# A change to a kernel

A Trainium2 kernel in raw Bass for eight cores. Each change is traced through the code before it is run; then its result is given, and at the end why.

## The inputs

From the reference program:

~~~python
D_MODEL = 1024
BATCH = 32
SEQ = 2048
DEPTH = 1
DEC_BATCH = 32
DEC_SEQ = 16
PAST_LEN = 2048
CHUNK = 64
LRU_WIDTH = D_MODEL // 2
ATTN_WIDTH = D_MODEL - LRU_WIDTH
HEAD_DIM = 64
N_HEADS = ATTN_WIDTH // HEAD_DIM
N_LRU_BLOCKS = 8
LRU_BLOCK = LRU_WIDTH // N_LRU_BLOCKS
CONV_WIDTH = 4
LRU_C = 8.0
LEFT_CHUNKS = 8
BAND = (LEFT_CHUNKS + 1) * CHUNK
MAX_REL = 128
D_FF = ((8 * D_MODEL // 3 + 255) // 256) * 256
IN_COLS = 2 * LRU_WIDTH + 3 * ATTN_WIDTH
EPS = 1e-6
CACHE_ROWS = min(LEFT_CHUNKS * CHUNK, PAST_LEN)
def setup_inputs(seed: int = 0) -> dict:
    key = jax.random.key(seed)
    ks = jax.random.split(key, 24)
    f32 = jnp.float32
    def nrm(k, shape, s):
        return s * jax.random.normal(k, shape, f32)
    u = jax.random.uniform(ks[14], (DEPTH, LRU_WIDTH), f32, 0.9, 0.999)
    s = u ** (1.0 / LRU_C)
    lam = jnp.log(s) - jnp.log1p(-s)
    return {
        'x_prompt': nrm(ks[0], (BATCH, SEQ, D_MODEL), 1.0),
        'x_sample': nrm(ks[1], (DEC_BATCH, DEC_SEQ, D_MODEL), 1.0),
        'state_conv': nrm(ks[2], (DEPTH, DEC_BATCH, CONV_WIDTH - 1, LRU_WIDTH), 1.0),
        'state_lru': nrm(ks[3], (DEPTH, DEC_BATCH, LRU_WIDTH), 0.5),
        'cache_k': nrm(ks[4], (DEPTH, DEC_BATCH, CACHE_ROWS, N_HEADS, HEAD_DIM), 1.0),
        'cache_v': nrm(ks[5], (DEPTH, DEC_BATCH, CACHE_ROWS, N_HEADS, HEAD_DIM), 1.0),
        'norm_mix': 1.0 + nrm(ks[6], (DEPTH, D_MODEL), 0.05),
        'w_in': nrm(ks[7], (DEPTH, D_MODEL, IN_COLS), D_MODEL ** -0.5),
        'conv_w': nrm(ks[8], (DEPTH, CONV_WIDTH, LRU_WIDTH), CONV_WIDTH ** -0.5),
        'conv_b': nrm(ks[9], (DEPTH, LRU_WIDTH), 0.02),
        'lru_wa': nrm(ks[10], (DEPTH, N_LRU_BLOCKS, LRU_BLOCK, LRU_BLOCK), LRU_BLOCK ** -0.5),
        'lru_ba': nrm(ks[11], (DEPTH, LRU_WIDTH), 0.02),
        'lru_wx': nrm(ks[12], (DEPTH, N_LRU_BLOCKS, LRU_BLOCK, LRU_BLOCK), LRU_BLOCK ** -0.5),
        'lru_bx': nrm(ks[13], (DEPTH, LRU_WIDTH), 0.02),
        'lru_lambda': lam,
        'rel_bias': nrm(ks[15], (DEPTH, N_HEADS, 2 * MAX_REL + 1), 0.1),
        'norm_lru_out': 1.0 + nrm(ks[16], (DEPTH, LRU_WIDTH), 0.05),
        'norm_attn_out': 1.0 + nrm(ks[17], (DEPTH, ATTN_WIDTH), 0.05),
        'w_out': nrm(ks[18], (DEPTH, D_MODEL, D_MODEL), D_MODEL ** -0.5),
        'norm_ffn': 1.0 + nrm(ks[19], (DEPTH, D_MODEL), 0.05),
        'w_gate': nrm(ks[20], (DEPTH, D_MODEL, D_FF), D_MODEL ** -0.5),
        'w_up': nrm(ks[21], (DEPTH, D_MODEL, D_FF), D_MODEL ** -0.5),
        'w_down': nrm(ks[22], (DEPTH, D_FF, D_MODEL), D_FF ** -0.5),
        'norm_final': 1.0 + nrm(ks[23], (D_MODEL,), 0.05),
    }
~~~

## The kernel

This version passes the check below. Parts that the changes do not touch are left out, as marked.

~~~python
import numpy as np
from contextlib import ExitStack
import concourse.bass as bass
import concourse.mybir as mybir
from concourse.bass_utils import run_bass_kernel_spmd
F32 = mybir.dt.float32
BF16 = mybir.dt.bfloat16
AF = mybir.ActivationFunctionType
ALU = mybir.AluOpType
D = 1024
LW = 512
DFF = 2816
# ... lines 13 to 28 left out
NSLOTS = 66
NCAST = 14
SS1, R1, SS2, R2, SS3, R3, SSA, SL0, RL, SCA = (0, 4, 8, 12, 16, 20, 24, 28, 32, 36)
# ... lines 32 to 34 left out
def tiles_of(NSEQ, SEQ, NS, DSEQ):
    NT = SEQ // 512
    tiles = []
    for s in range(NSEQ):
        for t in range(NT):
            tiles.append(dict(kind="p", s=s, t=t, nb=4, nr=128, ntok=512, nseg=1, L=512, last=(t == NT - 1),
                              row0=s * SEQ + t * 512, woff=(t % 2) * 512, vblk=[(4 * t + b) % 8 for b in range(4)]))
    tiles.append(dict(kind="s", s=0, t=0, nb=1, nr=NS * DSEQ, ntok=NS * DSEQ, nseg=NS, L=DSEQ, last=True, row0=0,
                      woff=512, vblk=[4]))
    return tiles
def casts_of(late_k):
    gu = [(g, i) for i in range(NF // 2) for g in "gu"]
    order = [("in", i) for i in (0, 2, 1, 3, 4, 5, 6, 7)] + [("v", 0), ("v", 1)] + [("out", i) for i in range(4)]
    ks, dn = [("k", 0), ("k", 1)], [("dn", half, i) for half in range(2) for i in range(6)]
    return order + (gu + dn + ks if late_k else gu[:16] + ks + gu[16:] + dn)
# ... lines 50 to 65 left out
def rounds_of(T, NS):
    us = units_of(T, NS)
    if T["kind"] == "s":
        return [[i, i + 1] for i in range(0, len(us), 2)] + [[]]
    out = []
    for i, (m, hg, kb, fst, lst) in enumerate(us):
        if fst or len(out[-1]) == 3:
            out.append([])
        out[-1].append(i)
    return out + [[]]
def plan_of(T, NS):
    plan = [[] for _ in range(NSLOTS)]
    def put(s, *step):
        plan[s].append(step)
# ... lines 80 to 86 stand in the diff
    for b in range(T["nb"]):
        put(34 + b if prompt else 24, "v", b)
# ... lines 89 to 96 stand in the diff
        for sq in range(NS):
            for half in range(2):
                put(25 + 7 * sq + half, "ckx", sq, half)
                put(26 + 7 * sq + half, "ck", sq, half)
            for i in range(4):
                put((28, 30, 31, 32)[i] + 7 * sq, "att", 4 * sq + i)
            put(29 + 7 * sq, "cv", sq, 0)
            put(30 + 7 * sq, "cv", sq, 1)
        put(54, "att", 4 * NS)
        put(55, "att", 4 * NS + 1)
        put(56, "sqA", 0)
    l = 0 if prompt else 10
    for pr in range(2):
        for q in range(2):
            c = 2 * pr + q
            put(l + (19, 29)[pr] + q, "conv", c)
            put(l + (21, 31)[pr] + q, "ucb", c)
            put(l + (21, 28)[pr] + q, "gelA", c)
            put(l + (23, 30)[pr] + q, "gelB", c)
# ... lines 116 to 122 stand in the diff
        put(18, "state")
    for b in range(T["nb"]):
        s = 39 + 4 * b if prompt else 56
        put(s, "sca", b)
        put(s + 1, "yab", b)
        put(s + 2, "tA", b)
        put(s + 3, "o", b, 0)
        put(s + 4 if prompt else s + 3, "o", b, 1)
# ... lines 131 to 136 stand in the diff
    dt = lambda n, s, k="ExternalInput", d=F32: nc.dram_tensor(n, s, d, kind=k).ap()
    xp = dt("x_prompt", [NSEQ * SEQ, D])
    xs = dt("x_sample", [NS * DSEQ, D])
    state_conv = dt("state_conv", [NS, 3, LW])
# ... lines 141 to 173 left out
    ext = dt("ext", [8, 400], "Internal")
    tiles = tiles_of(NSEQ, SEQ, NS, DSEQ)
    J = len(tiles)
    BLK, UN, GRP, KV, LAST = [0], [0], [0], [0], [0]
    for T in tiles:
# ... lines 179 to 190 left out
    fturn, mturn, mpos, xturn, fn, mn, mlast = {}, {}, {}, {}, [0] * 4, [0] * 3, 0
# ... lines 192 to 201 left out
    xload_at = {}
    for p in range(J + 2):
        for s in range(NSLOTS):
            now += 1
            if p >= 2 and s < tiles[p - 2]["nb"]:
                xturn["n3", p - 2, s] = len(xturn)
            if p < J and 5 <= s < 5 + tiles[p]["nb"]:
                xload_at[p, s - 5] = now
            if 1 <= p <= J:
# ... lines 211 to 215 left out
                else:
                    if ck[2] == 0:
                        for b in range(tiles[j]["nb"]):
                            take_f(("d", j, ck[1], b), b)
                    if ck[2] % 2 == 0:
                        i = ck[2] // 2
                        f_loads.append([(j, "dn", ck[1], i), 10 * j + 5 * ck[1] + i + 1 if i < 5 else
                                        ("d", j, ck[1], tiles[j]["nb"] - 1), now + (1 if i < 5 else 0)])
            for step in mix(p, s):
                nbank = 3 if tiles[p]["kind"] == "p" else 2
                kind, a = step[0], step[1:]
                if kind in ("t1", "t2", "tA", "in", "v", "k", "ssl", "o", "ck"):
# ... lines 228 to 231 left out
                elif kind == "att":
                    for i in rounds[p][a[0]]:
                        take_m(("s", p, i), nbank)
                if kind in ("sq1", "sq2"):
                    xturn["t" + kind[2], p, a[0]] = len(xturn)
                if kind == "ckx":
                    xturn["ck", p, a[0], a[1]] = len(xturn)
                if kind == "in" and a[0] % 2 == 0:
                    m_loads.append([(p, "in", a[0] // 2), ("in", p, a[0] + 1)])
                if kind in ("v", "k") and a[0] == 0:
                    for half in range(2):
                        m_loads.append([(p, kind, half), (kind, p, tiles[p]["nb"] - 1)])
                if kind == "o" and a == (0, 0):
                    for half in range(4):
                        m_loads.append([(p, "out", half), ("o", p, tiles[p]["nb"] - 1, 1)])
    xorder = list(xturn)
    casts = casts_of(SEQ >= 1536)
    cast_no = {key: i for i, key in enumerate(casts)}
    cast_at = cast_slots(len(casts))
    castpos = lambda key: NSLOTS * cast_at[cast_no[key]][0] + cast_at[cast_no[key]][1] + 9
    fslot = {l[0]: i for i, l in enumerate(f_loads)}
    mslot = {l[0]: i for i, l in enumerate(m_loads)}
# ... lines 254 to 260 stand in the diff
        for half in range(2):
            order += [(slot0 + (28 + 7 * (sq - 1) + half if sq else 10), 2, half, ("ck", sq, half)),
                      (slot0 + (31 + 7 * (sq - 1) + half if sq else 10), 3, half, ("cv", sq, half))]
    order = [o[3] for o in sorted(order, key=lambda o: o[:3])]
    with ExitStack() as es:
        sb = lambda n, s, d=F32: es.enter_context(nc.sbuf_tensor(n, s, d))
        sem = lambda n: es.enter_context(nc.semaphore(n))
        fw = sb("fw", [128, NFW, 2048], BF16)
        mw = sb("mw", [128, NMW, 2048], BF16)
        X = sb("X", [128, 2, 4, D])
# ... lines 271 to 284 left out
        xsb = sb("xsb", [128, 2, D], BF16)
# ... lines 286 to 289 left out
        gfin = sb("gfin", [128, D])
        gw = sb("gw", [128, 2, 4, 128], BF16)
        ident = sb("ident", [128, 128], BF16)
# ... lines 293 to 295 left out
        st = sb("st", [128, 96])
# ... lines 297 to 305 left out
        CB = lambda c: cst[:, 16 + c: 17 + c]
        HBA = lambda c: cst[:, 20 + c: 21 + c]
        HBX = lambda c: cst[:, 24 + c: 25 + c]
        C8 = lambda c: cst[:, 28 + c: 29 + c]
# ... lines 310 to 317 stand in the diff
        w_gu_r = {"g": w_gate.rearrange("(k p) c -> p k c", p=128), "u": w_up.rearrange("(k p) c -> p k c", p=128)}
        w_d_r = w_down.rearrange("(k p) c -> p k c", p=128)
        def scratch(key):
            kind, *i = key
# ... lines 322 to 346 left out
        identf, turnf = scr[:, 0, 0:128], scr[:, 0, 128:256]
        rows, cols = scr[0:64, 0, 256:384], scr[0:64, 0, 384:512]
        E8 = scr[0:8, 1, :]
        u_rows, u_misc, u_e8, u_cols, u_cst, u_gains = (sem("u_" + n) for n in ("rows", "misc", "e8", "cols", "cst", "gains"))
        u_clr, u_gst, u_id, u_half, u_lam, u_ext = (sem("u_" + n) for n in ("clr", "gst", "id", "half", "lam", "ext"))
# ... lines 352 to 354 left out
                     (norm_mix, 32), (norm_ffn, 40), (norm_lru_out, 48), (norm_attn_out, 52)]]
        def setup_sync(sp):
            for w, r in vectors[5:]:
                if r == 32:
# ... lines 359 to 365 stand in the diff
            for n in range(4):
                cast(g, n)
            g.memset(gst[:], 0.0).then_inc(u_gst, 1)
            g.memset(scr[:, 0, 0:256], 0.0).then_inc(u_id, 1)
            g.wait_ge(u_id, 1)
            g.affine_select(out=identf[:], in_=identf[:], pattern=[[-1, 128]], compare_op=ALU.not_equal, fill=1.0,
# ... lines 372 to 387 left out
        def setup_vector(v):
# ... lines 389 to 393 left out
            v.tensor_scalar(out=E8[:, 0:257], in0=E8[:, 0:257], scalar1=E8[:, 256:257], scalar2=8.0, op0=ALU.subtract,
                            op1=ALU.mult).then_inc(u_ext, 1)
# ... lines 396 to 398 left out
            for q in range(4):
                ch = slice(32 * q, 32 * q + 32)
                v.tensor_copy(out=gains[ch, :, :].rearrange("p g k -> p (g k)"), in_=cols[32:64, 32 * q:32 * q + 24]
                              ).then_inc(u_gains, 1)
                v.tensor_copy(out=cst[ch, 0:20], in_=cols[0:32, 32 * q:32 * q + 20])
                v.tensor_scalar(out=cst[ch, 20:28], in0=cols[0:32, 32 * q + 20:32 * q + 28], scalar1=0.5, scalar2=None,
# ... lines 405 to 411 stand in the diff
            v.tensor_scalar(out=cst[:, 32:36], in0=cst[:, 44:48], scalar1=-4.0, scalar2=None, op0=ALU.mult)
        def setup_scalar(a):
            a.dma_start(out=E8[:, 0:257], in_=rel_bias).then_inc(u_e8, 16)
            for w, r in vectors[:5]:
# ... lines 416 to 421 left out
            a.dma_start(out=gfin[:], in_=bass.AP(tensor=norm_final.tensor, offset=0, ap=[[0, 128], [1, D]])
                        ).then_inc(s_gfin, 16)
            a.wait_ge(u_cst, 4)
            a.activation(out=cst[:, 44:48], in_=cst[:, 44:48], func=AF.Exp, scale=-1.0).then_inc(u_lam, 1)
            a.wait_ge(u_lam, 1)
            a.activation(out=cst[:, 44:48], in_=cst[:, 44:48], func=AF.Ln, bias=1.0).then_inc(u_lam, 1)
        block = es.enter_context(nc.Block())
        s_f = [sem("f%d" % i) for i in range(NFW)]
        s_m = [sem("m%d" % i) for i in range(NMW)]
        s_y = [sem("y%d" % b) for b in range(4)]
        s_k, s_v, s_state, s_tail = sem("k"), sem("v"), sem("state"), sem("tail")
        s_ck, s_cv = [sem("ck%d" % h) for h in range(2)], [sem("cv%d" % h) for h in range(2)]
        f_filled = [sem("f_filled%d" % i) for i in range(4)]
        f_taken = [sem("f_taken%d" % i) for i in range(4)]
        m_filled = [sem("m_filled%d" % i) for i in range(3)]
        m_taken = [sem("m_taken%d" % i) for i in range(3)]
        p_pv, p_dn = sem("p_pv"), sem("p_dn")
        a_sq1, a_ucb, a_gsq, a_e1, a_e2, a_tg, a_sqrt, a_sqA, a_sq2, a_tanh, a_sq3, a_cv = (
# ... lines 440 to 448 stand in the diff
        bank = lambda key: mturn[key][0]
        fbank = lambda key: fturn[key][0]
        V = lambda T, c, k: tmp[:, c % 2, k - 1, 0:T["ntok"]]
        yv = lambda c: gbuf[:, c, :].bitcast(BF16)[:, 0:512]
# ... lines 453 to 456 left out
        xpar = (J - 1) % 2
        cstK = lambda half: X[:, xpar, 1 + half, :].rearrange("p (c f) -> p c f", c=2)
        cstV = lambda half: X[:, xpar, 3, :].rearrange("p (c f) -> p c f", c=2) if half == 0 else ya[:, 1:3, :]
# ... lines 460 to 479 left out
        def wait_xsb(e, key):
            i = xturn[key] - 2
            if i >= 0:
                old = xorder[i]
                if old[0] == "n3":
                    e.wait_ge(a_sq3, BLK[old[1]] + old[2] + 1)
                else:
# ... lines 487 to 492 stand in the diff
                return mturn[key][0]
            def f_free(key):
                if fturn[key][1]:
                    pe.wait_ge(f_taken[fturn[key][0]], fturn[key][1])
# ... lines 497 to 501 left out
            def transposes(key, signal, at, nr):
                pe.wait_ge(signal, at)
                t = free(key)
                q = xturn[key] % 2
                for k in range(8):
                    i = pe.transpose(out=bf8(t)[:, k, 0:nr], in_=xsb[0:nr, q, k * 128:(k + 1) * 128],
                                     identity=ident[0:nr, 0:nr])
                i.then_inc(m_filled[t], 1)
            def feed_forward(j, s):
                T = tiles[j]
                nb, nr, TS, ck = T["nb"], T["nr"], slice(0, T["ntok"]), chunk(j, s)
                if ck[0] in "gu":
                    f = ck[1]
                    if s == 0:
                        for b in range(nb):
# ... lines 517 to 544 left out
            def project(p, T, m):
                TS = slice(0, T["ntok"])
                if m == (8 if T["kind"] == "s" else 0):
                    for b in range(T["nb"]):
                        wait_taken(pe, ("t1", p, b))
# ... lines 550 to 567 left out
            def gates(p, T, c):
                TS = slice(0, T["ntok"])
# ... lines 570 to 574 left out
            def squares(p, T, pr):
                nr = T["nr"]
                pe.wait_ge(g_y2, 4 * p + 2 * pr + 2)
# ... lines 578 to 583 left out
            def scores(p, T, u):
                m, hg, kb, _, _ = units[p][u]
                t = free(("s", p, u))
                if T["kind"] == "p":
                    nk, kcol, qs, ncol = 128, ((4 * T["t"] + m - 4 + kb) % 8) * 128, slice(m * 128, (m + 1) * 128), 128
                    kbi = {3: 0, 4: 1}.get(kb)
                    bias = None if kbi is None else biasT[:, kbi, hg * 4:hg * 4 + 4, :]
                elif m < NS:
                    nk, kcol, qs, ncol = 128, kb * 128, slice(m * 16, m * 16 + 16), 16
                    bias = biasT[:, 0, hg * 4:hg * 4 + 4, 0:16] if kb == 3 else None
                else:
                    nk, kcol, qs, ncol = 64, 512, slice(0, 64), 64
                    bias = biasN[:, hg * 4:hg * 4 + 4, :]
# ... lines 597 to 630 left out
            def attention(p, T, i):
                if i == 0:
                    pe.wait_ge(g_mask, 1)
# ... lines 634 to 644 left out
            def y_transposes(p, T, b):
                nr = T["nr"]
                pe.wait_ge(d_yab, BLK[p] + b + 1)
                t = free(("tA", p, b))
                for hp in range(4):
                    i = pe.transpose(out=bf8(t)[:, hp, 0:nr], in_=yab[0:nr, b % 2, hp * 128:(hp + 1) * 128],
                                     identity=ident[0:nr, 0:nr])
                i.then_inc(m_filled[t], 1)
            def out(p, T, b, half):
                nr = T["nr"]
                if b == 0 and half == 0:
                    pe.wait_ge(g_yl, 4 * p + 4)
# ... lines 657 to 668 left out
            for p in range(J + 1):
                for s in range(NSLOTS):
                    if p:
                        feed_forward(p - 1, s)
# ... lines 673 to 679 stand in the diff
                            rows(p, T, kind, a[0])
                        elif kind == "ga":
                            gates(p, T, a[0])
                        elif kind == "ssl":
# ... lines 684 to 686 left out
                        elif kind == "att":
# ... lines 688 to 692 left out
                        elif kind == "t2":
                            transposes(("t2", p, a[0]), d_xs2, BLK[p] + a[0] + 1, T["nr"])
        @block.scalar
        def _(a):
            setup_scalar(a)
            def feed_forward(j, s):
                ck, TS = chunk(j, s), slice(0, tiles[j]["ntok"])
                if ck[0] == "g":
# ... lines 701 to 704 left out
                    a.activation(out=scr[:, f % 2, TS], in_=psF[fbank(("g", j, f))][:, TS], func=AF.Tanh,
                                 scale=0.5).then_inc(a_tanh, 1)
            def square3(j, b):
                nr, q = tiles[j]["nr"], xturn["n3", j, b] % 2
                for half in range(2):
                    wait_ftaken(a, ("d", j, half, b))
                wait_xsb(a, ("n3", j, b))
                a.activation(out=xsb[0:nr, q, :], in_=X[0:nr, j % 2, b, :], func=AF.Square,
# ... lines 713 to 719 stand in the diff
            def project(p, T, m):
                TS, c, t = slice(0, T["ntok"]), m % 4, bank(("in", p, m))
                wait_filled(a, ("in", p, m))
                if m < 4:
                    if p:
                        a.wait_ge(g_hist, 4 * (p - 1) + c + 1)
# ... lines 726 to 729 left out
                elif m < 8:
                    if p:
                        wait_filled(a, ("o", p - 1, tiles[p - 1]["nb"] - 1, 1))
# ... lines 733 to 740 left out
            def rows(p, T, which, b):
# ... lines 742 to 748 left out
                if T["last"]:
                    if which == "k" or T["kind"] == "s":
                        a.wait_ge(d_yab, BLK[p])
                    else:
                        a.wait_ge(g_hist, 4 * p + 4)
                    a.activation(out=kvst(T, which, b), in_=psM[t][0:nr, :], func=AF.Copy).then_inc(m_taken[t], 1)
            def conv_copy(p, T, c):
                TS = slice(0, T["ntok"])
# ... lines 757 to 760 left out
            def gelu_square(p, T, c):
                TS = slice(0, T["ntok"])
# ... lines 763 to 766 left out
            def gelu_tanh(p, T, c):
                a.wait_ge(g_g2, 4 * p + c + 1)
                a.activation(out=V(T, c, 1), in_=V(T, c, 1), func=AF.Tanh).then_inc(a_tg, 1)
            def gates(p, T, c):
                TS = slice(0, T["ntok"])
# ... lines 772 to 774 left out
                a.activation(out=V(T, c, 1), in_=psM[tr][:, TS], func=AF.Tanh, bias=HBA(c),
                             scale=0.5).then_inc(m_taken[tr], 1)
                wait_filled(a, ("ga", p, c, 1))
                if 4 * p + c - 1 > 0:
                    a.wait_ge(g_yl, 4 * p + c - 1)
                a.activation(out=V(T, c, 2), in_=psM[ti][:, TS], func=AF.Tanh, bias=HBX(c),
                             scale=0.5).then_inc(m_taken[ti], 1)
                wait_taken(a, ("ga", p, c, 0))
                a.activation(out=V(T, c, 3), in_=V(T, c, 1), func=AF.Exp, bias=HC8(c), scale=HC8(c)).then_inc(a_e1, 1)
                a.wait_ge(a_e1, 4 * p + c + 1)
                a.activation(out=V(T, c, 1), in_=V(T, c, 1), func=AF.Exp, bias=C8(c), scale=C8(c)).then_inc(a_e2, 1)
            def root(p, T, c):
                a.wait_ge(a_e2, 4 * p + c + 1)
                a.activation(out=V(T, c, 1), in_=V(T, c, 1), func=AF.Sqrt, bias=0.25, scale=-0.25).then_inc(a_sqrt, 1)
# ... lines 789 to 801 left out
            def exponentials(p, T, u):
                U, t, m = UN[p] + u, bank(("s", p, u)), units[p][u][0]
                wait_filled(a, ("s", p, u))
                if T["kind"] == "p":
                    if U >= 4:
                        a.wait_ge(p_pv, U - 3)
                    if units[p][u][2]:
                        a.activation(out=pT[:, U % 4, :], in_=psM[t][:], func=AF.Exp, scale=0.125).then_inc(m_taken[t], 1)
                    else:
# ... lines 811 to 813 left out
                        a.activation(out=pv[64:128, :, 64:128], in_=sv[64:128, :, 64:128], func=AF.Exp,
                                     scale=0.125).then_inc(m_taken[t], 1)
                else:
                    sv = psM[t][:].rearrange("p (j q) -> p j q", j=4)
                    pv = pT[:, U % 4, 0:256].rearrange("p (j q) -> p j q", j=4)
                    if m < NS:
                        a.wait_ge(g_z, u + 1)
                        a.activation(out=pv[:, :, m * 16:m * 16 + 16], in_=sv[:, :, 0:16], func=AF.Exp,
                                     scale=0.125).then_inc(m_taken[t], 1)
                    else:
                        a.wait_ge(p_pv, U - 3)
                        a.activation(out=pv[0:64, :, :], in_=sv[0:64, :, 0:64], func=AF.Exp,
                                     scale=0.125).then_inc(m_taken[t], 1)
            def square_y(p, T, b):
                nr = T["nr"]
                a.wait_ge(d_fin, GRP[p] + 2 * b + 2)
                if BLK[p] + b >= 1:
                    a.wait_ge(a_sqA, BLK[p] + b)
                a.activation(out=yab[0:nr, b % 2, :], in_=ya[0:nr, b, :], func=AF.Square,
                             accum_out=st[0:nr, SSA + b:SSA + b + 1]).then_inc(a_sqA, 1)
            def square2(p, T, b):
# ... lines 835 to 838 left out
                a.activation(out=xsb[0:nr, q, :], in_=X[0:nr, p % 2, b, :], func=AF.Square,
                             accum_out=st[0:nr, SS2 + b:SS2 + b + 1]).then_inc(a_sq2, 1)
            for p in range(J + 2):
                for s in range(NSLOTS):
                    if p >= 2 and s < tiles[p - 2]["nb"]:
# ... lines 844 to 876 left out
        def _(v):
            setup_vector(v)
            def feed_forward(j, s):
                T, ck, TS = tiles[j], chunk(j, s), slice(0, tiles[j]["ntok"])
                nb, nr = T["nb"], T["nr"]
                if ck[0] == "u":
# ... lines 883 to 885 left out
                    v.scalar_tensor_tensor(out=s0, in0=s0, scalar=1.0, in1=psF[tg][:, TS], op0=ALU.add,
                                           op1=ALU.mult).then_inc(f_taken[tg], 1)
                    wait_ftaken(v, ("g", j, f))
                    wait_ffilled(v, ("u", j, f))
                    v.scalar_tensor_tensor(out=hT[:, f, TS], in0=s0, scalar=0.5, in1=psF[tu][:, TS], op0=ALU.mult,
                                           op1=ALU.mult).then_inc(f_taken[tu], 1)
# ... lines 892 to 898 left out
            def final(j, b):
                nr = tiles[j]["nr"]
                v.wait_ge(s_gfin, 16)
                v.wait_ge(g_r3, BLK[j] + b + 1)
                v.scalar_tensor_tensor(out=X[0:nr, j % 2, b, :], in0=X[0:nr, j % 2, b, :], scalar=st[0:nr, R3 + b:R3 + b + 1],
                                       in1=gfin[0:nr, :], op0=ALU.mult, op1=ALU.mult).then_inc(d_y, 1)
            def scale(key, rcol, ready, at, done, par, nr, b):
                v.wait_ge(ready, at)
                v.tensor_scalar(out=xsb[0:nr, xturn[key] % 2, :], in0=X[0:nr, par, b, :],
                                scalar1=st[0:nr, rcol + b:rcol + b + 1], scalar2=None, op0=ALU.mult).then_inc(done, 1)
            def gained(key, dst, gain, nr, b):
# ... lines 910 to 912 left out
                v.tensor_tensor(out=dst[:, :, b * 128:b * 128 + nr], in0=bf8(t)[:, 0:n, 0:nr],
                                in1=gain.unsqueeze(2).to_broadcast([128, n, nr]),
                                op=ALU.mult).then_inc(m_taken[t], 1)
            def conv(p, T, c):
# ... lines 917 to 919 left out
                if T["kind"] == "s":
                    v.wait_ge(g_si, 3 * ((NS + 1) // 2))
                if 4 * p + c - 1 > 0:
                    v.wait_ge(d_yl, 4 * p + c - 1)
                    v.wait_ge(g_hp, 4 * p + c - 1)
# ... lines 925 to 931 left out
            def gelu(p, T, c):
                TS = slice(0, T["ntok"])
                v.wait_ge(a_tg, 4 * p + c + 1)
                v.scalar_tensor_tensor(out=gbuf[:, c, TS], in0=V(T, c, 1), scalar=1.0, in1=gbuf[:, c, TS], op0=ALU.add,
                                       op1=ALU.mult).then_inc(d_gl, 1)
            def gate(p, T, c):
                wait_taken(v, ("ga", p, c, 1))
                v.wait_ge(d_cv, 16 * p + 4 * c + 4)
                v.scalar_tensor_tensor(out=V(T, c, 2), in0=V(T, c, 2), scalar=1.0, in1=V(T, c, 4), op0=ALU.add,
                                       op1=ALU.mult).then_inc(d_iu, 1)
            def scan(p, T, c):
                TS = slice(0, T["ntok"])
# ... lines 944 to 946 left out
                v.tensor_tensor(out=V2, in0=V2, in1=V1, op=ALU.mult).then_inc(d_b, 1)
                v.wait_ge(d_b, 4 * p + c + 1)
                if p:
                    v.wait_ge(g_hp, 4 * (p - 1) + c + 1)
# ... lines 951 to 956 left out
                v.scalar_tensor_tensor(out=V2, in0=gbuf[:, c, TS], scalar=0.5, in1=V4, op0=ALU.mult,
                                       op1=ALU.mult).then_inc(d_yl, 1)
            def tail(p, T):
                v.wait_ge(g_w, GW[p + 1])
# ... lines 961 to 966 left out
            def sum_squares(p, T, pr):
                nb, nr, t = T["nb"], T["nr"], bank(("ssl", p, pr))
                wait_filled(v, ("ssl", p, pr))
                if pr == 0:
                    v.tensor_scalar(out=st[0:nr, SL0:SL0 + nb], in0=psM[t][0:nr, 0:nb], scalar1=1.0 / LW, scalar2=EPS,
                                    op0=ALU.mult, op1=ALU.add).then_inc(m_taken[t], 1)
                else:
                    wait_taken(v, ("ssl", p, 0))
                    v.scalar_tensor_tensor(out=st[0:nr, TLC:TLC + nb], in0=psM[t][0:nr, 0:nb], scalar=1.0 / LW,
                                           in1=st[0:nr, SL0:SL0 + nb], op0=ALU.mult, op1=ALU.add).then_inc(m_taken[t], 1)
            def finish(p, T, u):
# ... lines 978 to 989 left out
                v.tensor_tensor(out=ya[0:nq, b, hg * 256:(hg + 1) * 256].rearrange("p (h d) -> p h d", h=4),
                                in0=ov[:, :, 0:64], in1=r.unsqueeze(2).to_broadcast([nq, 4, 64]),
                                op=ALU.mult).then_inc(d_fin, 1)
            def scale_y(p, T, b):
                nr = T["nr"]
                v.wait_ge(g_sca, BLK[p] + b + 1)
                if b >= 2:
                    wait_filled(v, ("tA", p, b - 2))
                v.tensor_scalar(out=yab[0:nr, b % 2, :], in0=ya[0:nr, b, :], scalar1=st[0:nr, SCA + b:SCA + b + 1],
                                scalar2=None, op0=ALU.mult).then_inc(d_yab, 1)
            def residual(p, T, b, half):
                nr, t = T["nr"], bank(("o", p, b, half))
                xh = X[0:nr, p % 2, b, half * 512:(half + 1) * 512]
                wait_filled(v, ("o", p, b, half))
                v.scalar_tensor_tensor(out=xh, in0=psM[t][0:nr, :], scalar=st[0:nr, RL + b:RL + b + 1], in1=xh,
                                       op0=ALU.mult, op1=ALU.add).then_inc(m_taken[t], 1)
            def cached_keys(p, sq, half):
                q = xturn["ck", p, sq, half] % 2
                v.wait_ge(s_ck[half], 16 * (sq + 1))
                wait_xsb(v, ("ck", p, sq, half))
                v.tensor_copy(out=xsb[:, q, :].rearrange("p (cb f) -> p cb f", cb=2), in_=cstK(half)).then_inc(d_ck, 1)
            for p in range(J + 2):
                for s in range(NSLOTS):
                    if (p, s) == (0, 18):
                        v.wait_ge(u_misc, 16 * 4)
                        v.tensor_copy(out=gw[:], in_=gst[:])
                    if 1 <= p <= J:
                        feed_forward(p - 1, s)
                    if p >= 2 and 1 <= s <= tiles[p - 2]["nb"]:
# ... lines 1019 to 1027 stand in the diff
                        elif kind == "gelB":
                            gelu(p, T, x[0])
                        elif kind == "ga":
                            gate(p, T, x[0])
                        elif kind == "scan":
                            scan(p, T, x[0])
                        elif kind == "ssl":
# ... lines 1035 to 1041 left out
                        elif kind == "att" and x[0]:
# ... lines 1043 to 1050 left out
                        elif kind == "xs2":
                            scale(("t2", p, x[0]), R2, g_r2, BLK[p] + x[0] + 1, d_xs2, p % 2, T["nr"], x[0])
# ... lines 1053 to 1057 left out
        def _(g):
            setup_gpsimd(g)
            def rsqrt(nr, ss, tc, rc, ready, at, mid, done):
                g.wait_ge(ready, at)
                g.tensor_scalar(out=st[0:nr, tc:tc + 1], in0=st[0:nr, ss:ss + 1], scalar1=1.0 / D, scalar2=EPS, op0=ALU.mult,
                                op1=ALU.add).then_inc(mid, 1)
                g.wait_ge(mid, at)
                g.tensor_tensor(out=st[0:nr, rc:rc + 1], in0=st[0:nr, tc:tc + 1], in1=EM05[0:nr, :], op=ALU.pow).then_inc(done, 1)
            def store(j, b):
                T = tiles[j]
                nr, r0 = T["nr"], T["row0"] + b * 128
# ... lines 1069 to 1074 stand in the diff
                    if c == 0 and LAST[p]:
                        g.wait_ge(d_tail, LAST[p])
                    if T["kind"] == "s":
                        g.wait_ge(g_si, 3 * ((NS + 1) // 2))
                    for sg in range(T["nseg"]):
                        g.tensor_copy(out=tails[:, sg // 2, CV(sg):CV(sg) + 12].rearrange("p (j c) -> p j c", c=4)[:, :, c],
                                      in_=uv(T, c)[:, sg, T["L"]:T["L"] + 3]).then_inc(g_w, 1)
                if T["kind"] == "p":
                    g.wait_ge(d_cv, 16 * p + 4 * c + 4)
                    if T["last"]:
                        g.memset(upre[:, c, 0:3], 0.0).then_inc(g_hist, 1)
                    else:
                        g.tensor_copy(out=upre[:, c, 0:3], in_=upre[:, c, 512:515]).then_inc(g_hist, 1)
# ... lines 1088 to 1095 left out
            def gelu_poly(p, T, c):
                V1 = V(T, c, 1)
                g.wait_ge(a_gsq, 4 * p + c + 1)
                g.tensor_scalar(out=V1, in0=V1, scalar1=C1, scalar2=C0, op0=ALU.mult, op1=ALU.add).then_inc(g_g1, 1)
                g.wait_ge(g_g1, 4 * p + c + 1)
                g.tensor_tensor(out=V1, in0=V1, in1=gbuf[:, c, 0:T["ntok"]], op=ALU.mult).then_inc(g_g2, 1)
            def after_scan(p, T, c):
# ... lines 1103 to 1105 left out
                if T["last"]:
                    for sg in range(nseg):
                        g.tensor_copy(out=tails[:, sg // 2, HV(sg) + c:HV(sg) + c + 1],
                                      in_=seg(T, V4)[:, sg, L - 1:L]).then_inc(g_w, 1)
                    g.memset(hprev[:, c, 0:1], 0.0).then_inc(g_hp, 1)
                else:
                    g.tensor_copy(out=hprev[:, c, 0:1], in_=V4[:, T["ntok"] - 1:T["ntok"]]).then_inc(g_hp, 1)
                g.wait_ge(d_yl, 4 * p + c + 1)
                if c >= 2:
                    wait_filled(g, ("ssl", p, 0))
                elif p:
                    wait_filled(g, ("ssl", p - 1, 1))
                V2 = V(T, c, 2)
                g.tensor_tensor(out=y2[:, c % 2, TS], in0=V2, in1=V2, op=ALU.mult).then_inc(g_y2, 1)
                g.tensor_scalar(out=yv(c)[:, TS], in0=V2, scalar1=gains[:, 2, c:c + 1], scalar2=None,
                                op0=ALU.mult).then_inc(g_yl, 1)
            def lru_scale(p, T):
                nb, nr = T["nb"], T["nr"]
                wait_taken(g, ("ssl", p, 1))
                g.tensor_tensor(out=st[0:nr, RL:RL + nb], in0=st[0:nr, TLC:TLC + nb],
                                in1=EM05[0:nr, :].to_broadcast([nr, nb]), op=ALU.pow).then_inc(g_rl, 1)
                g.tensor_tensor(out=st[0:nr, SQL:SQL + nb], in0=st[0:nr, TLC:TLC + nb],
                                in1=EP05[0:nr, :].to_broadcast([nr, nb]), op=ALU.pow).then_inc(g_sql, 1)
            def attention_scale(p, T, b):
                nr, n = T["nr"], BLK[p] + b + 1
                g.wait_ge(a_sqA, n)
                g.tensor_scalar(out=st[0:nr, TAC + b:TAC + b + 1], in0=st[0:nr, SSA + b:SSA + b + 1], scalar1=1.0 / LW,
                                scalar2=EPS, op0=ALU.mult, op1=ALU.add).then_inc(g_ta, 1)
                g.wait_ge(g_ta, n)
                g.tensor_tensor(out=st[0:nr, SCA + b:SCA + b + 1], in0=st[0:nr, TAC + b:TAC + b + 1], in1=EM05[0:nr, :],
                                op=ALU.pow).then_inc(g_sa, 1)
                g.wait_ge(g_sa, n)
                g.wait_ge(g_sql, p + 1)
                g.tensor_tensor(out=st[0:nr, SCA + b:SCA + b + 1], in0=st[0:nr, SCA + b:SCA + b + 1],
                                in1=st[0:nr, SQL + b:SQL + b + 1], op=ALU.mult).then_inc(g_sca, 1)
# ... lines 1141 to 1146 left out
            def state(p):
                g.wait_ge(d_st, 1)
                g.wait_ge(g_hist, 4 * p)
                g.wait_ge(g_hp, 4 * p)
                g.wait_ge(s_v, 16 * KV[p])
                for kb in range((NS + 1) // 2):
                    for s2 in range(2):
                        sg = 2 * kb + s2
                        g.tensor_copy(out=upre[:, :, sg * 19:sg * 19 + 3],
                                      in_=tails[:, kb, CV(sg):CV(sg) + 12].rearrange("p (j c) -> p c j", c=4)).then_inc(g_si, 1)
                    g.tensor_copy(out=hprev[:, :, 2 * kb:2 * kb + 2],
                                  in_=tails[:, kb, 24:32].rearrange("p (s c) -> p c s", s=2)).then_inc(g_si, 1)
            def clear(p, u):
                U = UN[p] + u
                g.wait_ge(p_pv, U - 3)
                g.memset(pT[:, U % 4, 0:256], 0.0).then_inc(g_z, 1)
            def bias_tables():
                g.wait_ge(s_ext, 16)
                for i, base in enumerate([129, 1]):
                    g.dma_start(out=biasT[:, i, :, :],
                                in_=bass.AP(tensor=ext.tensor, offset=base, ap=[[1, 128], [400, 8], [1, 128]])).then_inc(s_bias, 16)
                for s in range(4):
                    g.dma_start(out=biasN[16 * s:16 * s + 16, :, 48 - 16 * s:64 - 16 * s],
                                in_=bass.AP(tensor=ext.tensor, offset=113, ap=[[1, 16], [400, 8], [1, 16]])).then_inc(s_bias, 16)
            for p in range(J + 2):
                for s in range(NSLOTS):
                    if (p, s) == (0, 14):
                        bias_tables()
                    if (p, s) == (0, 33):
                        g.wait_ge(s_bias, 16 * 6)
                        g.memset(biasT[0:64, 1, :, 0:64], NEG).then_inc(g_mask, 1)
                    if (p, s) in cast_at:
                        cast(g, cast_at.index((p, s)))
                    if p >= 2 and s < tiles[p - 2]["nb"]:
                        n = BLK[p - 2] + s + 1
# ... lines 1182 to 1191 stand in the diff
                            rows(p, T, kind, x[0])
                        elif kind == "gelA":
                            gelu_poly(p, T, x[0])
                        elif kind == "scan":
# ... lines 1196 to 1198 left out
                        elif kind == "att" and T["kind"] == "s":
# ... lines 1200 to 1208 left out
                        elif kind == "sq2":
                            rsqrt(T["nr"], SS2 + x[0], T2C + x[0], R2 + x[0], a_sq2, BLK[p] + x[0] + 1, g_t2, g_r2)
            for b in range(4):
                g.wait_ge(s_y[b], 16 * (J if b == 0 else J - 1))
            g.wait_ge(s_tail, 16 * 8 * (LAST[J - 1] + (NS + 1) // 2))
            g.wait_ge(s_k, 16 * KV[J])
            g.wait_ge(s_v, 16 * KV[J])
        @block.sync
        def _(sp):
            setup_sync(sp)
            for what, *x in order:
                if what == "f":
                    (j, kind, *at), _, _ = f_loads[x[0]]
                    if x[0] >= NFW:
                        last = f_loads[x[0] - NFW][1]
                        if isinstance(last, int):
                            sp.wait_ge(p_dn, last)
                        else:
                            wait_ffilled(sp, last)
                    w = scratch((kind, *at))
                    if j == 0:
                        sp.wait_ge(s_cast[cast_no[kind, *at] % NCAST], 16 * (cast_no[kind, *at] // NCAST + 1))
                    sp.dma_start(out=fw[:, x[0] % NFW, 0:w.shape[1]], in_=w).then_inc(s_f[x[0] % NFW], 16)
                elif what == "m":
                    (p, kind, i), _ = m_loads[x[0]]
                    if x[0] >= NMW:
                        wait_filled(sp, m_loads[x[0] - NMW][1])
# ... lines 1236 to 1249 stand in the diff
                    for src, dst in tail_views(state_conv, state_lru, NS):
                        sp.dma_start(out=dst, in_=src).then_inc(s_state, 16)
                elif what == "ck":
                    sq, half = x
                    if sq:
                        sp.wait_ge(d_ck, 2 * (sq - 1) + half + 1)
                    elif J >= 3:
                        sp.wait_ge(s_y[1 + half], 16 * (J - 2))
                    sp.dma_start(out=cstK(half), in_=cache_k[sq][half * 256:(half + 1) * 256, :].rearrange("(c p) f -> p c f", p=128)
                                 ).then_inc(s_ck[half], 16)
                elif what == "cv":
                    sq, half = x
                    if sq:
                        sp.wait_ge(a_cv, 4 * (sq - 1) + 2 * half + 2)
                    elif half == 0 and J >= 3:
                        sp.wait_ge(s_y[3], 16 * (J - 2))
                    elif half == 1:
                        sp.wait_ge(d_yab, BLK[J - 1])
                    sp.dma_start(out=cstV(half), in_=cache_v[sq][half * 256:(half + 1) * 256, :].rearrange("(c p) f -> p c f", p=128)
# ... lines 1269 to 1271 left out
def kernel(**inputs):
    NC = 8
    B, SEQ, _ = inputs["x_prompt"].shape
    DB, DSEQ, _ = inputs["x_sample"].shape
    NSEQ = B // NC
    NS = DB // NC
# ... lines 1278 to 1311 left out
~~~

## The check

Each version is built for the chip and then run in the instruction-level simulator with its race detector on. The run must end, and the outputs must be finite and agree with the reference within bounds. A version can fail by a data race, a semaphore race, a deadlock, NaN or inf, wrong values, a read of memory that it has not written, or a refusal by the build. The simulator fills memory that was never written with NaN and refuses most reads of bytes that still belong to an earlier tile.

## Change 1, to the kernel above

~~~diff
--- before.py
+++ after.py
@@ -80,7 +80,6 @@
     prompt = T["kind"] == "p"
     for b in range(T["nb"]):
         put(10 + b, "sq1", b)
-        put(11 + b, "xs1", b)
         put(13 + b, "t1", b)
     for i, m in enumerate(IN_ORDER[T["kind"]]):
         put(18 + i if prompt else 16 + i + 4 * (i >= 8), "in", m)
@@ -89,8 +88,6 @@
         if T["last"]:
             put(19 + b if prompt else 24, "k", b)
     if prompt:
-        for i in range(len(rounds_of(T, NS))):
-            put(34 + i, "att", i)
         for m in range(4):
             put(39 + 4 * m, "sqA", m)
     else:
@@ -116,7 +113,7 @@
             put(l + (24, 32)[pr] + q, "ga", c)
             put(l + (26, 34)[pr], "root", c)
             put(l + (27, 35)[pr] + q, "scan", c)
-        put(l + (31, 39)[pr], "ssl", pr)
+        put(l + (33 if prompt else 31, 39)[pr], "ssl", pr)
     put(l + 39, "rl")
     put(l + 38, "tail")
     if not prompt:
@@ -131,6 +128,10 @@
         put(s + 5, "sq2", b)
         put(s + 7, "xs2", b)
         put(s + 8, "t2", b)
+    if prompt:
+        for i in range(len(rounds_of(T, NS))):
+            first = [step for step in plan[34 + i] if step[0] in ("v", "o")]
+            plan[34 + i] = first + [("att", i)] + [step for step in plan[34 + i] if step[0] not in ("v", "o")]
     return plan
 def build(NSEQ, SEQ, NS, DSEQ=16):
     nc = bass.Bass("TRN2", target_bir_lowering=False)
@@ -254,7 +255,6 @@
     order = [(max(f_loads[i - NFW][2] if i >= NFW else 0, castpos(f_loads[i][0][1:]) if f_loads[i][0][0] == 0 else 0), 1,
               i, ("f", i)) for i in range(len(f_loads))]
     order += [(mpos[m_loads[i - NMW][1]] if i >= NMW else 0, 0, i, ("m", i)) for i in range(len(m_loads))]
-    order += [(xload_at[p, b] if p >= 1 else 0, -1, b, ("x", p, b)) for p, b in xload_at if p]
     slot0 = xload_at[J - 1, 0] - 5
     order += [(slot0 + 5, -2, 0, ("state",))]
     for sq in range(NS):
@@ -310,8 +310,8 @@
         HC8 = lambda c: cst[:, 32 + c: 33 + c]
         EM05 = cst[:, 40:41]
         EP05 = cst[:, 41:42]
-        s_x = [sem("x%d" % b) for b in range(4)]
-        s_ext, s_bias, s_gfin, g_mask = sem("ext"), sem("bias"), sem("gfin"), sem("g_mask")
+        s_x0, s_x = [sem("x0%d" % b) for b in range(4)], [sem("x%d" % b) for b in range(4)]
+        s_ext, s_bias, s_gfin, g_mask, d_ident = sem("ext"), sem("bias"), sem("gfin"), sem("g_mask"), sem("d_ident")
         s_cast = [sem("cast%d" % i) for i in range(NCAST)]
         w_in_r = w_in.rearrange("(k p) c -> p k c", p=128)
         w_out_r = w_out.rearrange("(k p) c -> p k c", p=128)
@@ -359,7 +359,7 @@
                     sp.wait_ge(u_clr, 1)
                 sp.dma_start(out=rows[r:r + w.shape[0], :], in_=w).then_inc(u_rows, 16)
             for b in range(4):
-                sp.dma_start(out=X[:, 0, b, :], in_=xp[b * 128:(b + 1) * 128, :]).then_inc(s_x[b], 16)
+                sp.dma_start(out=X[:, 0, b, :], in_=xp[b * 128:(b + 1) * 128, :]).then_inc(s_x0[b], 16)
             sp.wait_ge(u_ext, 2)
             sp.dma_start(out=ext, in_=E8[:, 0:400]).then_inc(s_ext, 16)
         def setup_gpsimd(g):
@@ -405,7 +405,7 @@
                                 op0=ALU.mult)
                 v.tensor_copy(out=cst[ch, 44:48], in_=cols[0:32, 32 * q + 28:32 * q + 32]).then_inc(u_cst, 1)
             v.wait_ge(u_id, 3)
-            v.tensor_copy(out=ident[:], in_=identf[:])
+            v.tensor_copy(out=ident[:], in_=identf[:]).then_inc(d_ident, 1)
             v.tensor_copy(out=turned[:], in_=turnf[:])
             v.wait_ge(u_lam, 2)
             v.tensor_scalar(out=cst[:, 28:32], in0=cst[:, 44:48], scalar1=-8.0, scalar2=None, op0=ALU.mult)
@@ -440,9 +440,9 @@
             sem("a_" + n) for n in ("sq1", "ucb", "gsq", "e1", "e2", "tg", "sqrt", "sqA", "sq2", "tanh", "sq3", "cv"))
         d_xs1, d_cv, d_iu, d_gl, d_b, d_scan, d_yl, d_rc, d_fin, d_ssl, d_yab, d_xs2, d_y, d_ck, d_tail, d_st = (
             sem("d_" + n) for n in ("xs1", "conv", "iu", "gl", "b", "scan", "yl", "rc", "fin", "ssl", "yab", "xs2", "y", "ck", "tail", "st"))
-        g_t1, g_r1, g_hist, g_g1, g_g2, g_hp, g_y2, g_rl, g_sql, g_ta, g_sa, g_sca, g_t2, g_r2, g_t3, g_r3, g_z, g_w, g_si, g_yl = (
+        g_t1, g_r1, g_hist, g_g1, g_g2, g_hp, g_y2, g_rl, g_sql, g_ta, g_sa, g_sca, g_t2, g_r2, g_t3, g_r3, g_z, g_w, g_si, g_yl, g_xs1 = (
             sem("g_" + n) for n in ("t1", "r1", "hist", "g1", "g2", "hp", "y2", "rl", "sql", "ta", "sa", "sca", "t2",
-                                    "r2", "t3", "r3", "z", "w", "si", "yl"))
+                                    "r2", "t3", "r3", "z", "w", "si", "yl", "xs1"))
         uv = lambda T, c: upre[:, c, 0:T["nseg"] * (3 + T["L"])].rearrange("p (s l) -> p s l", s=T["nseg"])
         seg = lambda T, V: V.rearrange("p (s l) -> p s l", s=T["nseg"])
         bf8 = lambda bank: psM[bank][:].bitcast(BF16).rearrange("p (k c) -> p k c", k=8)
@@ -487,6 +487,7 @@
                     wait_filled(e, old)
         @block.tensor
         def _(pe):
+            pe.wait_ge(d_ident, 1)
             def free(key):
                 if mturn[key][1]:
                     pe.wait_ge(m_taken[mturn[key][0]], mturn[key][1])
@@ -673,7 +674,7 @@
                     for kind, *a in mix(p, s):
                         T = tiles[p]
                         if kind == "t1":
-                            transposes(("t1", p, a[0]), d_xs1, BLK[p] + a[0] + 1, T["nr"])
+                            transposes(("t1", p, a[0]), g_xs1, BLK[p] + a[0] + 1, T["nr"])
                         elif kind == "in":
                             project(p, T, a[0])
                         elif kind in ("v", "k"):
@@ -713,7 +714,10 @@
                              accum_out=st[0:nr, SS3 + b:SS3 + b + 1]).then_inc(a_sq3, 1)
             def square1(p, T, b):
                 nr, q = T["nr"], xturn["t1", p, b] % 2
-                a.wait_ge(s_x[b], 16 * (p + 1))
+                if p:
+                    a.wait_ge(s_x[b], 16 * p)
+                else:
+                    a.wait_ge(s_x0[b], 16)
                 wait_xsb(a, ("t1", p, b))
                 a.activation(out=xsb[0:nr, q, :], in_=X[0:nr, p % 2, b, :], func=AF.Square,
                              accum_out=st[0:nr, SS1 + b:SS1 + b + 1]).then_inc(a_sq1, 1)
@@ -1019,9 +1023,7 @@
                         final(p - 2, s - 1)
                     for kind, *x in mix(p, s):
                         T = tiles[p]
-                        if kind == "xs1":
-                            scale(("t1", p, x[0]), R1, g_r1, BLK[p] + x[0] + 1, d_xs1, p % 2, T["nr"], x[0])
-                        elif kind == "t1":
+                        if kind == "t1":
                             gained(("t1", p, x[0]), actT, gains[:, 0, :], T["nr"], x[0])
                         elif kind == "conv":
                             conv(p, T, x[0])
@@ -1069,6 +1071,12 @@
                 g.wait_ge(d_y, BLK[j] + b + 1)
                 g.dma_start(out=(y_prompt if T["kind"] == "p" else y_sample)[r0:r0 + nr, :],
                             in_=X[0:nr, j % 2, b, :]).then_inc(s_y[b], 16)
+            def load_x(p, T, b):
+                if p >= 2:
+                    g.wait_ge(s_y[b], 16 * (p - 1))
+                r0 = T["row0"] + b * 128
+                g.dma_start(out=X[0:T["nr"], p % 2, b, :], in_=(xp if T["kind"] == "p" else xs)[r0:r0 + T["nr"], :]
+                            ).then_inc(s_x[b], 16)
             def history(p, T, c):
                 if T["last"]:
                     wait_taken(g, ("in", p, c))
@@ -1182,10 +1190,16 @@
                         rsqrt(tiles[p - 2]["nr"], SS3 + s, T3C + s, R3 + s, a_sq3, n, g_t3, g_r3)
                     if p >= 2 and 1 <= s <= tiles[p - 2]["nb"]:
                         store(p - 2, s - 1)
+                    if 1 <= p < J and 5 <= s < 5 + tiles[p]["nb"]:
+                        load_x(p, tiles[p], s - 5)
                     for kind, *x in mix(p, s):
                         T = tiles[p]
                         if kind == "sq1":
                             rsqrt(T["nr"], SS1 + x[0], T1C + x[0], R1 + x[0], a_sq1, BLK[p] + x[0] + 1, g_t1, g_r1)
+                            g.wait_ge(g_r1, BLK[p] + x[0] + 1)
+                            g.tensor_scalar(out=xsb[0:T["nr"], xturn["t1", p, x[0]] % 2, :], in0=X[0:T["nr"], p % 2, x[0], :],
+                                            scalar1=st[0:T["nr"], R1 + x[0]:R1 + x[0] + 1], scalar2=None,
+                                            op0=ALU.mult).then_inc(g_xs1, 1)
                         elif kind == "conv":
                             history(p, T, x[0])
                         elif kind in ("v", "k"):
@@ -1236,14 +1250,6 @@
                     if p == min(q for q in range(J) if (q, kind, i) in mslot):
                         sp.wait_ge(s_cast[cast_no[kind, i] % NCAST], 16 * (cast_no[kind, i] // NCAST + 1))
                     sp.dma_start(out=mw[:, x[0] % NMW, :], in_=scratch((kind, i))).then_inc(s_m[x[0] % NMW], 16)
-                elif what == "x":
-                    p, b = x
-                    T = tiles[p]
-                    if p >= 2:
-                        sp.wait_ge(s_y[b], 16 * (p - 1))
-                    r0 = T["row0"] + b * 128
-                    sp.dma_start(out=X[0:T["nr"], p % 2, b, :], in_=(xp if T["kind"] == "p" else xs)[r0:r0 + T["nr"], :]
-                                 ).then_inc(s_x[b], 16)
                 elif what == "state":
                     sp.wait_ge(s_tail, 16 * 8 * LAST[J - 1])
                     sp.wait_ge(d_tail, LAST[J - 1])
~~~

### Trace

1. The hunks, in the diff's order.
 - `plan_of`: the "xs1" step is removed.
 - `plan_of`: the early put of the prompt "att" steps is removed.
 - `plan_of`: prompt "ssl" 0 moves from slot 31 to 33; the sample stays at 41.
 - `plan_of`: "att" i is put back at the end, after "v"/"o" and before the rest of slot 34+i.
 - `order`: the "x" entries leave the sync queue.
 - Semaphores: `s_x0` (4) and `d_ident` are added, and `g_xs1` later.
 - Setup: the first X loads increment `s_x0[b]`; the `ident` copy increments `d_ident`.
 - PE: waits `d_ident` first; t1 transposes wait `g_xs1` in place of `d_xs1`.
 - ScalarE: `square1` waits `s_x0[b]` at 16 for p=0, else `s_x[b]` at 16*p.
 - VectorE: the xs1 branch goes.
 - GpSimd: `load_x` is added at slots 5 to 8, and the scaling of X into `xsb` is joined to "sq1".
 - Sync: the "x" branch goes.

2. Scaling on GpSimd. It writes `xsb[0:nr, q, :]` with q from `xturn["t1",p,b]`, which is still assigned, because `kind in ("sq1", "sq2")` fills that table and not "xs1". `square1` writes the same half first and increments `a_sq1`; `rsqrt` waits `a_sq1` at BLK[p]+b+1 before anything else, so the two writes are ordered. `R1` comes from the `pow` with `g_r1`, and the new `g.wait_ge(g_r1, BLK[p] + x[0] + 1)` is a semaphore wait on that producer. The Trainium skill's GPSIMD page warns that consecutive Pool instructions are no barrier between cores; the wait covers it.

3. Legality. The input is fp32 SBUF, the output bf16 SBUF, the scalar a [nr,1] fp32 SBUF column. No PSUM is touched. `after_scan` already runs a `tensor_scalar` of this form on this engine with `gains[:, 2, c:c + 1]`. The form is legal.

4. Is the next writer of that half of `xsb` ordered? At p=0, b=2 has turn 2, so `old` is ("t1",0,0), and `wait_xsb` waits for its PE transposes, which waited `g_xs1` at 1. For b=3 it is ("t1",0,1). Later t2, n3 and ck users wait the same way, so the chain PE-filled → `g_xs1` → GpSimd write is complete. Closed.

5. Does that make a cycle? ScalarE at slot 12 (b=2) waits for PE's t1 of b=0 at slot 13. That needs GpSimd's slot-10 write, which needs ScalarE's slot 10. GpSimd reaches slot 12 and waits for ScalarE's b=2, as its `rsqrt` wait already required. The added waits are on itself. No cycle arises there.

6. X reads and later writes. GpSimd reads X[:, p%2, b] after `a_sq1`, which follows ScalarE's wait on the load. VectorE's `residual` rewrites X after `wait_filled("o", ...)`; PE got there after `g_xs1`. So both the load and the new read precede the residual write, without VectorE waiting `g_r1`.

7. Counts on `s_x`. Loads through GpSimd begin at p=1. At p=1 the wait is 16; at p=2, 32; at the sample tile p=J-1, b=0 has loads 1..J-1, and the wait is 16*(J-1). For b=1..3 the sample has no load and no square. Can two loads on one semaphore be in flight together? GpSimd issues load p+1 of b after its own wait on `a_sq1` for tile p, and `square1` had waited for load p. So there is one at a time. Setup's loads use `s_x0`, so the SP and GpSimd queues do not mix on one semaphore.

8. `load_x` against the older tenant. At p=2, slot 5, the wait is `s_y[0]` ≥ 16, from `store(0, 0)` issued by GpSimd at slot 1. At a general p the stores of tiles 0..p-2 give 16*(p-1). The store is earlier in the same queue and waits only for `d_y`. The wait therefore ends, and X is read out before it is refilled. The sample load touches block 0 only; `cstK` and half 0 of `cstV` use blocks 1 to 3 under their own `s_y` waits, unchanged.

9. Sync queue. Only entries are removed, and none of the remaining waits names an X load. `xload_at` still feeds `slot0`. The unpacking of "x" is gone with its entries, so nothing falls through.

10. `ident`. Formerly the VectorE scaling stood between `ident` and PE. Now GpSimd could signal before VectorE has copied it, so is the read covered? PE's first instruction is `pe.wait_ge(d_ident, 1)`, and the copy carries the increment. `turned`, copied next, has no increment. Its readers are not printed, but if PE reads it in scores at slot 34, `project` has by then done `wait_taken(pe, ("t1", p, b))`, whose increments come from `gained` on VectorE after the whole of setup. VectorE's copy waits `u_id` from GpSimd setup, and no printed line there waits for PE, so the new wait ends.

11. "ssl" at slot 33. `squares` waits `g_y2` at 4p+2, met by `after_scan` of c=0,1 at slots 27 and 28. The next writers of `y2`, c=2 and 3 at slots 35 and 36, wait `wait_filled(g, ("ssl", p, 0))`, and 33 is before 35. "ssl" 0 is put before "ga" 3 within slot 33, on all engines alike. With three M banks: "ga" 2 takes two, "ssl" one, "ga" 3 two. The last two are freed by ScalarE's slot-32 gates, and the "ssl" bank by VectorE first in slot 33. No circle.

12. Bank turns are recomputed from `mix(p, s)`, which PE, VectorE and GpSimd walk too. Its definition is left out; the printed uses show one order for all.

13. "o" before "att". "o" b,0 is at slot 42+4b and "o" b,1 at 43+4b. The full prompt shape (two groups per block, five units each) gives rounds of 3 and 2, so the last "att" is at slot 50. In slot 42 PE now runs `out(0,0)` before att 8. It needs tA taken by VectorE at slot 41 and a bank freed by earlier exponentials. Those wait `p_pv` at U-3; such PV products are in att 7 or earlier if the left-out `attention` runs them a round behind.

14. VectorE in that slot runs `residual` first, waiting for an "o" that PE issues first; then finish, which follows att on PE. A score in att 8 needing the "o" bank gets it from that residual. In the reverse order, VectorE's finish could have held the residual back while PE wanted the bank; this order is no tighter.

15. In slot 43 `square_y` for b=1 stays after att, waiting `d_fin` at GRP+4, finished at slot 42. In slot 46 `xs2` 0 now follows `residual(1,0)` on VectorE; it waits `g_r2` only, fed by sq2 at slot 44, whose residuals on b=0 were at 42 and 43. In slot 47 t2 follows "o"; PE waits `d_xs2` from slot 46. All point backward.

16. The build. `g_xs1` adds one name and one string in matching positions, 21 each. "x00".."x03" differ from "x0".."x3". Six more semaphores are small against the 256 on the core, of which some are reserved. Any use of `s_x` in the left-out lines cannot be seen.

17. Weighing: no printed line gives a fault. The riskiest new access is GpSimd's write of `xsb`, closed by the `a_sq1` wait in front and `g_xs1` behind; the lost ordering of `ident` is closed by `d_ident`. The remaining risk is a bank circle in the unseen attention lines. The forecast is a pass.

Verdict before the run: it passes the check (chance of passing: 86 in 100).

### Result

The version passed the check.

## Why change 1 passed

A near version failed with a data race:

~~~text
RaceCondition: Single-core race (core 0)
READ(ident) without proper synchronization with prior op WRITE(ident) which is DVE instruction #23, but this READ is only synchronized with DVE instructions through #22.
Prior Instruction I-29576 : DVE TensorCopy out=[dt.bfloat16@ident_set:[[128, 128], [1, 128]]] in=[dt.float32@scr_set:[[1024, 128], [1, 128]]] 
Current Instruction I-47 :  PE Matmult out=[dt.bfloat16@psM1_set:[[1024, 128], [1, 128]]] in=[dt.bfloat16@ident_set:[[128, 128], [1, 128]], dt.bfloat16@xsb_set:[[2048, 128], [1, 128]]] start_tensor_calc=True stop_tensor_calc=True is_transpose=True tile_size=(128, 128) tile_position=(0, 0) 
~~~

From that version to this one:

~~~diff
--- before.py
+++ after.py
@@ -311,6 +311,6 @@
         EM05 = cst[:, 40:41]
         EP05 = cst[:, 41:42]
-        s_x = [sem("x%d" % b) for b in range(4)]
-        s_ext, s_bias, s_gfin, g_mask = sem("ext"), sem("bias"), sem("gfin"), sem("g_mask")
+        s_x0, s_x = [sem("x0%d" % b) for b in range(4)], [sem("x%d" % b) for b in range(4)]
+        s_ext, s_bias, s_gfin, g_mask, d_ident = sem("ext"), sem("bias"), sem("gfin"), sem("g_mask"), sem("d_ident")
         s_cast = [sem("cast%d" % i) for i in range(NCAST)]
         w_in_r = w_in.rearrange("(k p) c -> p k c", p=128)
@@ -360,5 +360,5 @@
                 sp.dma_start(out=rows[r:r + w.shape[0], :], in_=w).then_inc(u_rows, 16)
             for b in range(4):
-                sp.dma_start(out=X[:, 0, b, :], in_=xp[b * 128:(b + 1) * 128, :]).then_inc(s_x[b], 16)
+                sp.dma_start(out=X[:, 0, b, :], in_=xp[b * 128:(b + 1) * 128, :]).then_inc(s_x0[b], 16)
             sp.wait_ge(u_ext, 2)
             sp.dma_start(out=ext, in_=E8[:, 0:400]).then_inc(s_ext, 16)
@@ -406,5 +406,5 @@
                 v.tensor_copy(out=cst[ch, 44:48], in_=cols[0:32, 32 * q + 28:32 * q + 32]).then_inc(u_cst, 1)
             v.wait_ge(u_id, 3)
-            v.tensor_copy(out=ident[:], in_=identf[:])
+            v.tensor_copy(out=ident[:], in_=identf[:]).then_inc(d_ident, 1)
             v.tensor_copy(out=turned[:], in_=turnf[:])
             v.wait_ge(u_lam, 2)
@@ -488,4 +488,5 @@
         @block.tensor
         def _(pe):
+            pe.wait_ge(d_ident, 1)
             def free(key):
                 if mturn[key][1]:
@@ -714,5 +715,8 @@
             def square1(p, T, b):
                 nr, q = T["nr"], xturn["t1", p, b] % 2
-                a.wait_ge(s_x[b], 16 * (p + 1))
+                if p:
+                    a.wait_ge(s_x[b], 16 * p)
+                else:
+                    a.wait_ge(s_x0[b], 16)
                 wait_xsb(a, ("t1", p, b))
                 a.activation(out=xsb[0:nr, q, :], in_=X[0:nr, p % 2, b, :], func=AF.Square,
~~~

The change takes the scaling of X into `xsb` away from VectorE, and that scaling was PE's link to `ident`. In the kernel before the change PE waited `d_xs1`, incremented by a VectorE instruction issued after `setup_vector`, so reaching that count put the `ident` copy ahead of PE's read. Now PE's first transposes wait `g_xs1`, raised by GpSimd, which says nothing of that copy.

The new lines that keep it right are `v.tensor_copy(out=ident[:], in_=identf[:]).then_inc(d_ident, 1)` and `pe.wait_ge(d_ident, 1)` at the head of the PE program.

The near version lacks both. Its message names that pair: the DVE TensorCopy I-29576 writing `ident`, and the PE Matmult I-47 with `is_transpose=True` reading `ident` and `xsb`, synchronized with DVE only through #22 while the copy is #23. The message reports the missing order, and the Trainium skill's page "Trainium Architecture — The Big Picture" gives the rule: engines synchronize only through semaphores.

The near version also kept `s_x[b]` for both the setup load on sync and the later loads, now on GpSimd. Its run stopped at `ident`, so whether that sharing would be reported is not shown. Here `s_x0` separates them, and `square1` waits 16*p for later tiles.

On a chip. No chip run of this version is shown, and a pass in the simulator leaves that open.

The trace in hindsight. The forecast was right. Step 10 decided it: it saw that GpSimd could signal before VectorE had copied `ident`, and named both `d_ident` lines. Step 7 gave the split of `s_x0` from `s_x`, with the right counts.

No step's conclusion is plainly false. Step 11 counted the banks of slots 32 and 33 without the "in" steps, which also take M banks (`bank(("in", p, m))`) and reach slot 33 if `IN_ORDER` has the sixteen entries that the eight "in" casts imply, so its account of which step frees which bank is incomplete. Steps 12 and 13 rested on left-out lines: the body of `mix`, and `attention` with its lag of PV behind scores. Step 10 left the readers of `turned` open. The pass settles these doubts for the simulator only, the bank circle of step 17 among them.

To carry over. When a producing step moves to another engine, list every buffer its consumer had ordered only through the old engine's semaphore, setup constants such as `ident` included, and check that each is still covered by some wait.
